# A change to a kernel

A Trainium2 kernel in raw Bass. Each change is traced through the code before it is run; then its result is given, and at the end why.

## The inputs

From the reference program:

~~~python
D_MODEL = 1024
BATCH = 1
SEQ = 1024
DEPTH = 1
DEC_BATCH = 8
DEC_SEQ = 4
PAST_LEN = 4096
PAGE_SIZE = 128
N_HEADS = 8
QK_NOPE = 64
QK_ROPE = 32
V_DIM = 64
Q_LORA = 384
KV_LORA = 256
CONV_DIM = 512
CONV_WIDTH = 31
D_FF = 2816
N_MEM = 256
MEM_HEADS = 4
MEM_HEAD_DIM = D_MODEL // MEM_HEADS
ROPE_BASE = 10000.0
EPS = 1e-6
QUERY_BLOCK = 128
NEG_INF = -1e30
ATTN_SCALE = (QK_NOPE + QK_ROPE) ** -0.5
MEM_SCALE = MEM_HEAD_DIM ** -0.5
D_IN = Q_LORA + KV_LORA + QK_ROPE + 2 * CONV_DIM
D_MIX = N_HEADS * V_DIM + CONV_DIM
kernel_name = 'hymba_mla_conformer_macaron_decoder_step'
~~~

The reference program's inputs, by name, type and shape:

~~~text
x_prompt: float32 [1, 1024, 1024]
x_sample: float32 [8, 4, 1024]
mem_prompt: float32 [1, 256, 1024]
cache_kv_latent: float32 [1, 320, 128, 256]
cache_k_rope: float32 [1, 320, 128, 32]
state_conv: float32 [1, 8, 30, 512]
cache_mem_k: float32 [1, 8, 256, 4, 256]
cache_mem_v: float32 [1, 8, 256, 4, 256]
page_table: int32 [8, 32]
ffn1_norm: float32 [1, 1024]
ffn1_w_gate: float32 [1, 1024, 2816]
ffn1_w_up: float32 [1, 1024, 2816]
ffn1_w_down: float32 [1, 2816, 1024]
mix_norm: float32 [1, 1024]
w_in: float32 [1, 1024, 1696]
q_norm: float32 [1, 384]
w_q_up: float32 [1, 384, 768]
kv_norm: float32 [1, 256]
w_k_up: float32 [1, 256, 8, 64]
w_v_up: float32 [1, 256, 8, 64]
conv_w: float32 [1, 31, 512]
conv_b: float32 [1, 512]
conv_ln_g: float32 [1, 512]
conv_ln_b: float32 [1, 512]
w_out: float32 [1, 1024, 1024]
cross_norm: float32 [1, 1024]
mem_norm: float32 [1, 1024]
w_cq: float32 [1, 1024, 1024]
w_mk: float32 [1, 1024, 1024]
w_mv: float32 [1, 1024, 1024]
w_co: float32 [1, 1024, 1024]
ffn2_norm: float32 [1, 1024]
ffn2_w_gate: float32 [1, 1024, 2816]
ffn2_w_up: float32 [1, 1024, 2816]
ffn2_w_down: float32 [1, 2816, 1024]
final_norm: float32 [1024]
~~~

## The kernel

This version passes the check below. Parts that the changes do not touch are left out, as marked.

~~~python
from contextlib import ExitStack
import numpy as np
import concourse.bass as bass
from concourse import mybir
F32 = mybir.dt.float32
F32R = mybir.dt.float32r
I32 = mybir.dt.int32
ALU = mybir.AluOpType
ACT = mybir.ActivationFunctionType
AX_X = mybir.AxisListType.X
P = 128
D_MODEL = 1024
SEQ = 1024
DEC_BATCH = 8
# ... lines 15 to 17 left out
N_HEADS = 8
# ... lines 19 to 21 left out
V_DIM = 64
Q_LORA = 384
KV_LORA = 256
CONV_DIM = 512
CONV_WIDTH = 31
D_FF = 2816
N_MEM = 256
# ... lines 29 to 34 left out
MEM_SCALE = MEM_HEAD_DIM ** -0.5
NS = DEC_BATCH * DEC_SEQ
T = SEQ + NS
NTT = 3
TT = T // NTT
KC = D_MODEL // P
QT = SEQ // P
# ... lines 42 to 49 left out
HALVES = N_PAGES // HALF_PAGES
UNITS = DEC_BATCH * HALVES
SLOTS = 5
US = PAST + SEQ + DEC_BATCH * (PAST + DEC_SEQ)
U_S0 = PAST + SEQ
# ... lines 55 to 64 stand in the diff
G_FFN1, G_MIX, G_CROSS, G_MEM, G_FFN2, G_FINAL = (8 * i for i in range(6))
G_Q = 48
G_KV = 51
G_CONVB = 53
G_LNG = 57
G_LNB = 61
N_G = 65
C_IDENT = 0
# ... lines 73 to 79 left out
C_ROW = C_FOLD + P
C_COS = -(-(C_ROW + 1) // 8) * 8
# ... lines 82 to 112 left out
        self.eng, self.sem, self.base, self.n, self.stack = eng, sem, 0, 0, []
# ... lines 114 to 125 left out
def hybrid_layer(nc, a, o):
    ctx = ExitStack()
    with ctx:
        base0 = -(-nc.sbuf_base // 32) * 32
        limit = nc.sbuf_usable_end
        def at(name, shape, off, dt=F32):
            size = 4
            for s in shape[1:]:
                size *= s
            assert off + size <= limit, (name, off, size, limit)
            return nc.alloc_sbuf_tensor_at(name, shape, dt, offset=off)
# ... lines 137 to 144 left out
        x_off = cur[0]
        x_res = put("x_res", [P, KC, T])
        raw_off = cur[0]
        w_raw = put("w_raw", [P, 2, 1024])
        w_hi = put("w_hi", [P, 2, 1024], F32R)
# ... lines 150 to 152 left out
        const_off = cur[0]
        const = put("const", [P, N_C])
        gains = put("gains", [P, N_G])
        conv_w = put("conv_w", [P, 4, CONV_WIDTH])
        epsc = put("epsc", [P, 1])
        rows = put("rows", [P, UNITS], I32)
        small_off = cur[0]
        small = put("small", [P, 64])
# ... lines 161 to 164 left out
        rest = cur[0]
        ident = const[:, C_IDENT:C_IDENT + P]
        ones = const[:, C_ONES:C_ONES + P]
        h_hi = at("h_hi", [P, KC, T], rest, F32R)
        h_lo = at("h_lo", [P, KC, T], rest + 4 * KC * T, F32R)
        h_end = rest + 8 * KC * T
# ... lines 171 to 175 left out
        vrows = at("vrows", [N_G, P], h_end + 8192)
        cwrows = at("cwrows", [CONV_WIDTH, CONV_DIM], h_end + 8192 + 512)
        y_out = at("y_out", [P, 2, D_MODEL], rest)
        def norm_tiles(tag, off):
            sz = 4 * TT
            return dict(sq=at("sq" + tag, [P, 4, TT], off), xn=at("xn" + tag, [P, 4, TT], off + 4 * sz),
                        rt=at("rt" + tag, [P, 2, TT], off + 8 * sz), rs=at("rs" + tag, [P, 2, TT], off + 10 * sz))
        def late_tiles(tag, squares, factors, sums, roots):
            return dict(sq=at("sq" + tag, [P, NTT, TT], squares), rs=at("rs" + tag, [P, NTT, TT], factors),
                        acc=at("acc" + tag, [P, NTT, TT], sums), rt=at("rt" + tag, [P, 2, TT], roots))
# ... lines 186 to 190 left out
        o_off = (limit - 4 * 9 * 512) // 32 * 32
        uy_off = o_off - 4 * 5 * US
        uy_off = uy_off // 32 * 32
        o_nat = at("o_nat", [P, QT + 1, N_HEADS * V_DIM], o_off)
        nt_mix = norm_tiles("_mix", o_off)
        uy = at("uy", [P, 5, US], uy_off)
# ... lines 197 to 223 left out
        kr_off = rest + SLOT
        c_off = [rest] + [kr_off + 8 * ROW_KEYS * QK_ROPE + n * SLOT for n in range(SLOTS - 1)]
        c_nat = [at("c_nat%d" % n, [P, ROW_KEYS, KV_LORA], off) for n, off in enumerate(c_off)]
        kr_nat = at("kr_nat", [P, 2, ROW_KEYS * QK_ROPE], kr_off)
        wk_raw = at("wk_raw", [P, 2, 1024], hi_off)[:, :, 512:1024]
        wk_t = at("wk_t", [QK_NOPE, N_HEADS, KV_LORA], c_off[4])
# ... lines 230 to 274 stand in the diff
        cs = at("cs", [NS, 2, MEM_HEADS * N_MEM], rest + 40960)
        cp_t = at("cp_t", [P, 8, NS], rest + 49152)
        ps = ctx.enter_context(nc.psum_tensor("ps", [P, 8, 512], F32))
        sems = {}
        def sem(name):
            if name not in sems:
                sems[name] = ctx.enter_context(nc.semaphore(name))
# ... lines 282 to 291 stand in the diff
        def product(pe, out, slot, c0, m, hi, lo, start, stop, first_of_unit=False):
            mm = pe.matmul(out, w_hi[:, slot, c0:c0 + m], hi, start=start, stop=False)
            if first_of_unit:
                mm.then_inc(w_used, 1)
            pe.matmul(out, w_hi[:, slot, c0:c0 + m], lo, start=False, stop=False)
            return pe.matmul(out, w_lo[:, slot, c0:c0 + m], hi, start=False, stop=stop)
        gains_in_d, pages_in, aux_landed, rows_done = (
# ... lines 299 to 307 left out
        kv_stored, cs_stored, mkv_stored = sem("kv_stored"), sem("cs_stored"), sem("mkv_stored")
# ... lines 309 to 317 left out
        x_moved, ropes_in, wq_split = sem("x_kept_and_back"), sem("ropes_in"), sem("wq_split")
        x_keep = nc.dram_tensor("x_keep", (P, KC * T), F32, kind="Internal").ap()
        (wkt_pe, wkt_act, ql_mm, ql_done, turned_pe, turned_act, turned_dve, sc_mm, mx_done, mx_mm, nmr_done, nmb_done,
         dexp_done, dpt_mm, dpt_act, dpt_dve, dsums, pv_done, ob_done, ot_mm, ol_done, cvs) = (
            sem(n) for n in ("wkt_pe", "wkt_act", "ql_mm", "ql_done", "keys_turned", "keys_taken_act", "keys_taken_dve",
# ... lines 323 to 334 stand in the diff
            sem(n) for n in ("ckt_pe", "ckt_act", "ckt_dve", "csc_mm", "cnm", "cexp", "cpn", "cpt_pe", "cpt_act",
                             "cpv_done", "cacc", "coh_pe", "coh_act", "coh_dve", "yt_pe", "y_act"))
        chain = sem("dve_chain")
        steps = Steps(nc.vector, chain)
        SETS = [(t, range(h0, h0 + n)) for t in range(QT) for n in [4 if t < 2 else 2 if t < 4 else 1]
                for h0 in range(0, N_HEADS, n)]
# ... lines 341 to 378 left out
        CONV_TOTAL = 4 * (CONV_WIDTH + 1)
        TURNS = 9
        ACT_TURNS = (0, 2, 3, 5, 6, 8)
        TURN_OF = [(0, 0), (0, 1), (0, 2), (0, 3), None, (1, 0), (1, 1), (1, 2), (1, 3)]
        def key_turn_taken(h, i):
            on_act = sum(x <= i for x in ACT_TURNS)
            if i in ACT_TURNS:
                return turned_act, len(ACT_TURNS) * h + on_act
            return turned_dve, (TURNS - len(ACT_TURNS)) * h + i + 1 - on_act
# ... lines 388 to 411 left out
            def split_all(self):
                return self.split_done(len(self.tiles) - 1)
# ... lines 414 to 441 left out
            def pe(self, pe):
                for tt, (c0, w) in enumerate(self.tiles):
                    if tt >= 2:
                        pe.wait_ge(self.s_rt, self.ot + tt - 1)
                    for k in range(self.n):
                        i = tt * self.n + k
                        pe.wait_ge(self.s_sq, self.of + i + 1)
                        pe.matmul(ps[:, 6 + tt % 2, 0:w], ones, self.nt["sq"][:, i % 4, 0:w],
                                  start=(k == 0), stop=(k == self.n - 1)).then_inc(self.s_ms, 1)
# ... lines 451 to 500 left out
            def split_all(self):
                return self.split_done(NTT - 1)
# ... lines 503 to 541 left out
            def root(self, act, tt):
                act.wait_ge(self.s_ms, self.of + KC * (tt + 1))
                if tt >= 2:
                    act.wait_ge(self.s_rs, self.ot + tt - 1)
                act.activation(self.nt["rt"][:, tt % 2, :], ps[:, 6 + tt % 2, 0:TT], ACT.Sqrt, bias=epsc[:, 0:1],
                               scale=1.0 / D_MODEL).then_inc(self.s_rt, 1)
            def recip(self, dve, tt):
                dve.wait_ge(self.s_rt, self.ot + tt + 1)
                dve.reciprocal(self.rs[:, tt, :], self.nt["rt"][:, tt % 2, :]).then_inc(self.s_rs, 1)
# ... lines 551 to 568 left out
            def act(self, act, ready, roots=True):
                for s, v in ready:
                    act.wait_ge(s, v)
                self.splits(lambda tt, k: self.high(act, tt, k), (lambda tt: self.root(act, tt)) if roots else None)
            def dve(self, dve, recips=True):
                self.splits(lambda tt, k: self.low(dve, tt, k), (lambda tt: self.recip(dve, tt)) if recips else None)
# ... lines 575 to 714 left out
        def linear_loads(sp, u0, w, kc, n_units, cols):
            wr = w.rearrange("(k p) f -> p k f", p=P)
            with sp.Fori(0, n_units // 2) as m:
                for s in range(2):
                    sp.wait_ge(w_split, u0 + 2 * m + s - 1)
                    sp.dma_start(w_raw[:, s, 0:kc * cols].rearrange("p (k f) -> p k f", k=kc),
                                 wr[:, :, bass.ds((2 * m + s) * cols, cols)]).then_inc(w_landed[s], 16)
        class Linear:
            mm_done, taken = sem("linear_mm"), sem("linear_taken")
# ... lines 724 to 726 left out
            def pe(self, pe):
                with pe.Fori(0, KC // 2) as m:
                    for s in range(2):
                        pe.wait_ge(w_split, self.u0 + 2 * m + s + 1)
                        for tt in range(NTT):
                            for ready, value in self.h_ready(tt):
                                pe.wait_ge(ready, value)
                            pe.wait_ge(self.taken, self.o + NTT * (2 * m + s) + tt + 1)
                            for k in range(KC):
                                mm = product(pe, ps[:, NTT * s + tt, 0:TT], s, k * P, P,
# ... lines 737 to 747 stand in the diff
                            x = x_res[:, bass.ds(2 * m + s, 1), tt * TT:(tt + 1) * TT]
                            dve.tensor_tensor(x, x, ps[:, NTT * s + tt:NTT * s + tt + 1, 0:TT],
# ... lines 750 to 755 stand in the diff
                        for tt in range(NTT):
                            act.wait_ge(self.taken, self.o + 2 * NTT + NTT * (2 * m + s) + tt + 1)
                            self.nxt.square(act, 2 * m + s, tt)
        ffn1_n, mix_n = LateNorm(G_FFN1, nt_ffn), LateNorm(G_MIX, nt_ffn)
        ffn1 = FFN(0, 0, ffn1_n, mix_n, a["ffn1_w_gate"][0], a["ffn1_w_up"][0], a["ffn1_w_down"][0], [])
        z_dve, z_mm, gate_rs = sem("z_dve"), sem("z_mm"), sem("conv_gate_scaled")
        kv_n = Norm(2, KV_LORA, G_KV, TILES, nt_mix, lambda k, c0, w: z[:, 3 + k, c0:c0 + w],
                    lambda k, c0, w: ckv_hi[:, k, c0:c0 + w], lambda k, c0, w: ckv_lo[:, k, c0:c0 + w],
                    inplace=lambda k, c0, w: z[:, 3 + k, c0:c0 + w], pool_low=True)
        q_n = Norm(3, Q_LORA, G_Q, TILES, nt_mix, lambda k, c0, w: z[:, k, c0:c0 + w],
# ... lines 766 to 775 stand in the diff
        ffn2 = FFN(1, U_FFN2, ffn2_n, fin_n, a["ffn2_w_gate"][0], a["ffn2_w_up"][0], a["ffn2_w_down"][0],
                   [(w_co.taken, w_co.TOTAL)])
        TOK = [(t * P, P) for t in range(QT)] + [(SEQ, NS)]
# ... lines 779 to 781 left out
        def _(sp):
            sp.dma_start(const[:, :], a["const"]).then_inc(const_in, 16)
            for i, (c0, w) in enumerate(TOK):
                if i >= 2:
                    sp.wait_ge(xt_done, 2 * (i - 1))
                src = a["x_prompt"][0, c0:c0 + w, :] if i < QT else a["x_sample"].rearrange("b t d -> (b t) d")
# ... lines 788 to 836 left out
            sp.wait_ge(ropes_in, 16 * N_HEADS)
            for r in range(2):
                sp.wait_ge(rope_done, NTT * (r + 1))
                for n in range(4):
# ... lines 841 to 857 stand in the diff
                sp.dma_start(ck[:, b, :, :], a["cache_mem_k"][0, b].rearrange("(t p) h d -> p t (h d)", p=P)).then_inc(ck_landed[b], 16)
                sp.dma_start(cv[:, b, :, :], a["cache_mem_v"][0, b].rearrange("(t p) h d -> p t (h d)", p=P)).then_inc(cv_landed[b], 16)
            with sp.Fori(1, DEC_BATCH // 2) as i:
                for half in range(2):
                    sp.wait_ge(ckt_pe, 4 * (2 * i + half - 1))
                    sp.dma_start(ck[:, half, :, :], a["cache_mem_k"][0, bass.ds(2 * i + half, 1)].rearrange("a (t p) h d -> p (a t) (h d)", p=P)).then_inc(ck_landed[half], 16)
# ... lines 864 to 867 left out
            for i, (c0, w) in enumerate(TOK):
                sp.wait_ge(y_act, 2 * (i + 1))
                dst = o[0][0, c0:c0 + w, :] if i < QT else o[1].rearrange("b t d -> (b t) d")
# ... lines 871 to 877 left out
        def _(pool):
            pool.memset(epsc[:, :], EPS).then_inc(eps_in, 1)
            def split(m, s, first=False, w=1024):
                n = 2 * m + s
                pool.wait_ge(w_landed[s], 16 * (m + 1))
                if not first:
                    wait_apart(pool, w_used, n)
                pool.tensor_copy(w_hi[:, s, 0:w], w_raw[:, s, 0:w]).then_inc(w_hi_done, 1)
                low_part(m, s, w)
            def low_part(m, s, w=1024):
                pool.wait_ge(w_hi_done, 2 * m + s + 1)
                pool.tensor_tensor(w_lo[:, s, 0:w], w_raw[:, s, 0:w], w_hi[:, s, 0:w].bitcast(F32),
                                   ALU.subtract).then_inc(w_split, 1)
# ... lines 891 to 912 left out
            for h in range(UNITS):
# ... lines 914 to 919 left out
                elif h >= SLOTS:
                    pool.wait_ge(pv_done, h - SLOTS + 1)
                index = bass.IndirectOffsetOnAxis(ap=rows[:, h:h + 1], axis=0)
                pool.indirect_dma_start(c_nat[slot(h)[0]][:, :, :].rearrange("p k c -> p (k c)"), None, c_rows, index)\
                    .then_inc(c_in[slot(h)[0]], 16)
                if h >= 2:
# ... lines 926 to 938 stand in the diff
        def _(pe):
            pe.wait_ge(const_in, 16)
            for i, (c0, w) in enumerate(TOK):
                pe.wait_ge(x_landed[i % 2], 16 * (i // 2 + 1))
                for b, ev in ((0, xt_act), (1, xt_dve)):
                    if i >= 2:
                        pe.wait_ge(ev, i - 1)
                    for k in range(4):
                        f0 = (4 * b + k) * P
                        mm = pe.transpose(ps[:, 2 * (i % 2) + b, k * P:k * P + w], x_in[0:w, i % 2, f0:f0 + P],
# ... lines 949 to 959 stand in the diff
            with pe.Fori(0, 3) as m:
                for s in range(2):
                    pe.wait_ge(w_split, U_WIN + 2 * m + s + 1)
# ... lines 963 to 1224 left out
            mm.then_inc(ql_mm, 1)
            pe.wait_ge(ql_done, 7)
            for b in range(DEC_BATCH):
                out = ps[0:NS, 6, b * NS:(b + 1) * NS]
                pe.matmul(out, q_rows[:, 0, b, :], c_s[:, 0, :], start=True, stop=False)
                pe.matmul(out, q_rows[:, 1, b, :], c_s[:, 1, :], start=False, stop=False)
# ... lines 1231 to 1260 stand in the diff
                    pe.wait_ge(lmu, tt - 1)
                for k in range(4):
                    mm = pe.matmul(ps[:, 4 + tt % 2, 0:w], ones, uy[:, k, c0:c0 + w], start=(k == 0), stop=(k == 3))
                mm.then_inc(lm_mm, 1)
            def ln_variances(tt):
                c0, w = TILES[tt]
                if tt >= 2:
                    pe.wait_ge(lrt, tt - 1)
                for k in range(4):
# ... lines 1270 to 1309 stand in the diff
                for s in range(2):
                    pe.wait_ge(w_split, U_CQ + 2 * h + s + 1)
                    for tt in range(NTT):
                        pe.wait_ge(*cross_n.split_done(tt))
                        for k in range(KC):
                            mm = product(pe, ps[:, NTT * s + tt, 0:TT], s, k * P, P, h_hi[:, k, tt * TT:(tt + 1) * TT],
# ... lines 1316 to 1415 left out
        def _(act):
# ... lines 1417 to 1511 left out
            def d_exp(b, d):
# ... lines 1513 to 1516 left out
                if d < 2:
                    rows, out, src = P, p_soft[:, d * 512:(d + 1) * 512], ps[:, 4 + d, :]
                else:
                    rows, out, src = NS, p_soft[0:NS, 1024:1024 + NS], s_new[:, b, :]
                act.activation(out, src, ACT.Exp, bias=d_stat[0:rows, 1, b:b + 1], scale=1.0,
                               accum_out=d_sum[0:rows, b, d:d + 1]).then_inc(dexp_done, 1)
            def d_probs(b):
                act.wait_ge(dpt_mm, 3 * b + 2)
                if b:
# ... lines 1526 to 1531 stand in the diff
                    act.wait_ge(wkt_pe, 4)
                for i in ACT_TURNS:
                    if h < UNITS:
                        keys_taken(h, i)
                    if h % 2 == 0 and 2 <= h <= UNITS and i >= 5:
# ... lines 1537 to 1548 stand in the diff
                if tt >= 2:
                    act.wait_ge(lsub, 4 * (tt - 1))
                act.activation(ln_mu[:, tt % 2, 0:w], ps[:, 4 + tt % 2, 0:w], ACT.Copy, scale=1.0 / CONV_DIM).then_inc(lmu, 1)
                for k in range(4):
                    act.wait_ge(lsub, 4 * tt + k + 1)
                    if tt >= 1:
                        act.wait_ge(lv_mm, 4 * (tt - 1) + k + 1)
                    act.activation(ln_sq[:, k, 0:w], uy[:, k, c0:c0 + w], ACT.Square).then_inc(lsq, 1)
            def ln_root(tt):
                c0, w = TILES[tt]
                act.wait_ge(lv_mm, 4 * (tt + 1))
                if tt >= 2:
                    act.wait_ge(lsc, 5 * (tt - 1))
                act.activation(ln_rt[:, tt % 2, 0:w], ps[:, 6 + tt % 2, 0:w], ACT.Sqrt, bias=epsc[:, 0:1],
                               scale=1.0 / CONV_DIM).then_inc(lrt, 1)
            def ln_silus(tt):
# ... lines 1565 to 1616 stand in the diff
                    if t >= 2:
                        act.wait_ge(xt_pe, QT * h + t - 1)
                    act.activation(xp[:, t % 2, :], ps[:, t % 2, 0:N_MEM], ACT.Exp, bias=stat(1, t),
                                   scale=MEM_SCALE, accum_out=stat(2, t)).then_inc(xexp, 1)
# ... lines 1621 to 1675 left out
        def _(dve):
            ffn1_n.start(dve)
            for i, (c0, w) in enumerate(TOK):
                dve.wait_ge(xt_done, 2 * i + 2)
                dve.tensor_copy(x_res[:, 4:8, c0:c0 + w],
# ... lines 1681 to 1689 stand in the diff
            steps.mark(dve.memset(kr_s[:, :], 0.0))
            dve.wait_ge(gains_in, 2)
            ffn1.dve(dve)
            dve.nop().then_inc(z_dve, 2 * NTT)
            dve.nop().then_inc(u_mul, 4)
            dve.nop().then_inc(gate_rs, NTT)
# ... lines 1696 to 1878 left out
            for h in range(UNITS + 3):
# ... lines 1880 to 1885 left out
                for i in range(TURNS):
# ... lines 1887 to 1895 left out
                    if h % 2 == 1 and 3 <= h <= UNITS + 1:
                        b = (h - 3) // 2
                        if i == 1:
# ... lines 1899 to 1904 stand in the diff
                        dve.tensor_copy(q_rp[32 * j:32 * j + NS, :, j, :, :], ps[32 * j:32 * j + NS, 5, 0:N_HEADS * NS].rearrange(
                            "p (h b t) -> p b h t", h=N_HEADS, b=DEC_BATCH)).then_inc(ql_done, 1)
                    dve.wait_ge(ql_mm, 2)
                    for k in range(2):
                        dve.tensor_copy(q_lat[:, k, :, :, :], ps[:, 4, k * 256:(k + 1) * 256].rearrange(
                            "p (h b t) -> p b h t", h=N_HEADS, b=DEC_BATCH)).then_inc(ql_done, 1)
                    dve.wait_ge(ql_mm, 3)
                    steps.mark(dve.tensor_tensor(s_new[:, :, :], ps[0:NS, 6, 0:DEC_BATCH * NS].rearrange("p (b n) -> p b n", b=DEC_BATCH),
# ... lines 1913 to 1915 left out
                    steps.mark(dve.tensor_reduce(d_mx[0:NS, :, 2:3], s_new[:, :, :], AX_X, ALU.max))
                    steps.wait()
# ... lines 1918 to 1929 stand in the diff
                for k in range(4):
                    x = uy[:, k, c0:c0 + w]
                    dve.tensor_tensor(x, x, ln_mu[:, tt % 2, 0:w], ALU.subtract).then_inc(lsub, 1)
            def ln_scaled(tt):
                c0, w = TILES[tt]
                dve.wait_ge(lrt, tt + 1)
                dve.reciprocal(ln_rs[:, tt % 2, 0:w], ln_rt[:, tt % 2, 0:w]).then_inc(lsc, 1)
                dve.wait_ge(lsc, 5 * tt + 1)
                for k in range(4):
                    x = uy[:, k, c0:c0 + w]
                    dve.tensor_tensor(x, x, ln_rs[:, tt % 2, 0:w], ALU.mult).then_inc(lsc, 1)
            def ln_low(tt):
# ... lines 1942 to 1963 stand in the diff
                for s in range(2):
                    for tt in range(NTT):
                        dve.wait_ge(xq_mm, 2 * NTT * h + NTT * s + tt + 1)
                        dve.tensor_tensor(xq_h[:, s, tt * TT:(tt + 1) * TT], ps[:, NTT * s + tt, 0:TT], cross_n.rs[:, tt, :],
                                          ALU.mult).then_inc(xq_dve, 1)
# ... lines 1969 to 2056 left out
def kernel(**inputs):
# ... lines 2058 to 2066 left out
    a["const"] = nc.dram_tensor("in_const", (P, N_C), F32, kind="ExternalInput").ap()
# ... lines 2068 to 2071 left out
~~~

## The check

Each version is built for the chip and then run in the instruction-level simulator with its race detector on. The run must end, and the outputs must be finite and agree with the reference within bounds. A version can fail by a data race, a semaphore race, a deadlock, NaN or inf, wrong values, a read of memory that it has not written, or a refusal by the build. The simulator fills memory that was never written with NaN and refuses most reads of bytes that still belong to an earlier tile.

## Change 1, to the kernel above

~~~diff
--- before.py
+++ after.py
@@ -55,10 +55,10 @@
 U_FFN = 2 * FF_CHUNKS + KC * FF_ROUNDS * len(FF_GROUPS)
 U_WIN = U_FFN
 U_KV = U_WIN + 14
-U_OUT = U_KV + 2
-U_MK = U_OUT + KC
-U_MV = U_MK + KC
-U_CQ = U_MV + KC
+U_MV = U_KV + 2
+U_MK = U_MV + KC
+U_OUT = U_MK + KC
+U_CQ = U_OUT + KC
 U_CO = U_CQ + KC
 U_FFN2 = U_CO + KC
 U_ALL = U_FFN2 + U_FFN
@@ -230,45 +230,42 @@
         wv_raw = at("wv_raw", [P, 2, N_HEADS * V_DIM], c_off[1])
         ql_off = c_off[SLOTS - 1] + SLOT
         q_lat = at("q_lat", [P, 2, DEC_BATCH, N_HEADS, DEC_SEQ], ql_off)
-        o_lat = at("o_lat", [P, 2, N_HEADS, NS], ql_off + 2048)
-        o_b = at("o_b", [P, KV_LORA], ql_off + 4096)
-        s_new = at("s_new", [NS, DEC_BATCH, NS], ql_off + 5120)
-        nm_row = at("nm_row", [1, 4, NS], ql_off + 6144)
-        m_row = at("m_row", [1, NS], ql_off + 6656)
-        p_new = at("p_new", [P, NS], ql_off + 6784)
-        d_mx = at("d_mx", [P, DEC_BATCH, 3], ql_off + 6912)
-        d_sum = at("d_sum", [P, DEC_BATCH, 3], ql_off + 7008)
-        d_stat = at("d_stat", [P, 4, DEC_BATCH], ql_off + 7104)
+        o_lat = at("o_lat", [P, 2, N_HEADS, NS], ql_off + 5184)
+        o_b = at("o_b", [P, KV_LORA], ql_off + 4160)
+        s_new = at("s_new", [NS, DEC_BATCH, NS], ql_off + 2048)
+        nm_row = at("nm_row", [1, 4, NS], ql_off + 3072)
+        m_row = at("m_row", [1, NS], ql_off + 3584)
+        p_new = at("p_new", [P, NS], ql_off + 3712)
+        d_mx = at("d_mx", [P, DEC_BATCH, 3], ql_off + 3840)
+        d_sum = at("d_sum", [P, DEC_BATCH, 3], ql_off + 3936)
+        d_stat = at("d_stat", [P, 4, DEC_BATCH], ql_off + 4032)
         assert ql_off + 7232 <= uy_off, (ql_off + 7232, uy_off)
         c_t = at("c_t", [P, 2, 4, 512], raw_off)
         kr_t = at("kr_t", [P, 512], raw_off + 16384)
         p_tr = at("p_tr", [P, 2, 512], raw_off + 18432)
         p_soft = at("p_soft", [P, T], const_off + 4 * C_COS)
         q_rp = at("q_rp", [P, DEC_BATCH, 4, N_HEADS, DEC_SEQ], const_off + 4 * C_SIN)
-        ln_off = h_end
-        ln_mu = at("ln_mu", [P, 2, TT], ln_off)
-        ln_sq = at("ln_sq", [P, 4, TT], ln_off + 8 * TT)
-        ln_rt = at("ln_rt", [P, 2, TT], ln_off + 24 * TT)
-        ln_rs = at("ln_rs", [P, 2, TT], ln_off + 32 * TT)
-        ln_y = at("ln_y", [P, 4, TT], ln_off + 40 * TT)
-        assert ln_off + 56 * TT <= uy_off
         mk_t = at("mk_t", [P, KC, N_MEM], h_end)
         mv_n = at("mv_n", [P, 2, D_MODEL], h_end + 8192)
+        ln_sq = at("ln_sq", [P, 4, TT], h_end + 16384)
+        assert h_end + 16384 + 16 * TT <= uy_off
+        ln_mu = at("ln_mu", [P, 2, TT], const_off + 4 * C_COS)
+        ln_rt = at("ln_rt", [P, 2, TT], const_off + 4 * C_COS + 8 * TT)
+        ln_rs = at("ln_rs", [P, 2, TT], const_off + 4 * C_COS + 16 * TT)
+        mem_in = at("mem_in", [P, 2, D_MODEL], x_off)
+        mv_t = at("mv_t", [P, KC, N_MEM], x_off)
+        mem_sq = at("mem_sq", [P, 2, D_MODEL], x_off + 8 * T)
+        mn_hi = at("mn_hi", [P, KC, N_MEM], x_off + 8 * T, F32R)
+        mn_lo = at("mn_lo", [P, KC, N_MEM], x_off + 8 * T + 8192, F32R)
+        mk_n = at("mk_n", [P, 2, D_MODEL], o_off)
         xq_h = at("xq_h", [P, 2, T], h_end + 16384)
         xo_off = h_end + 16384 + 8 * T
         xo = at("xo", [P, QT + 1, D_MODEL], xo_off)
-        mem_in = at("mem_in", [P, 2, D_MODEL], xo_off)
-        mn_hi = at("mn_hi", [P, KC, N_MEM], rest, F32R)
-        mn_lo = at("mn_lo", [P, KC, N_MEM], rest + 8192, F32R)
-        mem_t = at("mem_t", [P, KC, N_MEM], rest + 16384)
-        mv_t = at("mv_t", [P, KC, N_MEM], rest + 24576)
-        mk_n = at("mk_n", [P, 2, D_MODEL], rest + 32768)
-        nt_x = norm_tiles("_x", xo_off + 8192)
         xt_off = xo_off + 4 * 9 * D_MODEL
         xp = at("xp", [P, 2, N_MEM], xt_off)
         xpt = at("xpt", [P, 2, 2, P], xt_off + 2048)
         xq_s = at("xq_s", [P, KC, NS], xt_off + 4096)
-        nt_cross = late_tiles("_cross", h_end, xt_off + 5120, h_end + 20 * TT, h_end + 12 * TT)
+        nt_cross = late_tiles("_cross", xo_off, xt_off + 5120, xo_off + 12 * TT, xo_off + 24 * TT)
         ck = at("ck", [P, 2, 2, D_MODEL], rest)
         cv = at("cv", [P, 2, 2, D_MODEL], rest + 16384)
         ck_t = at("ck_t", [P, KC, N_MEM], rest + 32768)
@@ -282,10 +279,10 @@
             return sems[name]
         w_landed = [sem("w_landed0"), sem("w_landed1")]
         w_hi_done, w_split, w_used = sem("w_hi_done"), sem("w_split"), sem("w_used")
-        const_in, setup_ps, gains_in = sem("const_in"), sem("setup_ps"), sem("gains_in")
+        const_in, gains_in = sem("const_in"), sem("gains_in")
         eps_in = sem("eps_in")
         x_landed = [sem("x_landed0"), sem("x_landed1")]
-        xt_done, xt_act, xt_dve = sem("xt_done"), sem("xt_act"), sem("xt_dve")
+        xt_done, xt_act, xt_dve = sem("xt_done_and_setup_ps"), sem("xt_act"), sem("xt_dve")
         def wait_apart(eng, s, value):
             eng.wait_ge(s, value)
             eng.nop(nofuse=True)
@@ -323,12 +320,12 @@
                              "scores_mm", "maxima", "maxima_turned_and_spread", "row_maxima", "biases", "dexp_done",
                              "dp_turned", "dp_taken_act", "dp_taken_dve", "dsums_and_recips", "dpv_done",
                              "o_scaled", "o_folded", "ol_done", "conv_steps"))
-        (vup_mm, vup_done, mixh_pe, mixh_act, mixh_dve, lm_mm, lmu, lsub, lsq, lv_mm, lrt, lsc, lsilu, lhi, ln_lo) = (
-            sem(n) for n in ("vup_mm", "vup_done", "mixh_pe", "mixh_act", "mixh_dve", "ln_mean_mm", "ln_mu", "ln_sub",
+        (vup_done, mixh_pe, mixh_act, mixh_dve, lm_mm, lmu, lsub, lsq, lv_mm, lrt, lsc, lsilu, lhi, ln_lo) = (
+            sem(n) for n in ("vup_done", "vup_mm_and_mixh_pe", "mixh_act", "mixh_dve", "ln_mean_mm", "ln_mu", "ln_sub",
                              "ln_sq", "ln_var_mm", "ln_rt", "ln_scaled", "ln_silu", "ln_hi", "ln_lo"))
-        (memt_pe, memt_act, mkv_mm, mkv_ev, mkvt_pe, mkvt_act, xq_mm, xq_dve, xqs_done, xs_mm, xnm, xexp, xt_pe,
+        (memt_pe, memt_act, memt_dve, mem_normed, x_back, mkv_mm, mkv_ev, mkvt_act, xq_mm, xq_dve, xqs_done, xs_mm, xnm, xexp, xt_pe,
          xt_ev, xpv, xo_done) = (
-            sem(n) for n in ("memt_pe", "memt_act", "mkv_mm", "mkv_ev", "mkvt_pe", "mkvt_act", "xq_mm",
+            sem(n) for n in ("memt_and_mkvt_pe", "memt_act", "memt_dve", "mem_normed", "x_back", "mkv_mm", "mkv_ev", "mkvt_act", "xq_mm",
                              "xq_dve", "xqs_done", "xs_mm", "xnm", "xexp", "xt_pe", "xt_ev", "xpv", "xo_done"))
         (ckt_pe, ckt_act, ckt_dve, csc_mm, cnm, cexp, cpn, cpt_pe, cpt_act, cpv_done, cacc, coh_pe, coh_act, coh_dve,
          yt_pe, y_act) = (
@@ -737,11 +734,11 @@
                                              h_hi[:, k, tt * TT:(tt + 1) * TT], h_lo[:, k, tt * TT:(tt + 1) * TT],
                                              k == 0, k == KC - 1, tt == 0 and k == 0)
                             mm.then_inc(self.mm_done, 1)
-            def dve(self, dve):
+            def dve(self, dve, rest_in=()):
                 self.nxt.start(dve)
                 if self.nth == 0:
                     dve.nop().then_inc(self.taken, 2 * NTT)
-                with dve.Fori(0, KC // 2) as m:
+                def added(m):
                     for s in range(2):
                         for tt in range(NTT):
                             dve.wait_ge(self.mm_done, self.o + NTT * (2 * m + s) + tt + 1)
@@ -750,6 +747,11 @@
                                               ALU.add).then_inc(self.taken, 1)
                         for tt in range(NTT):
                             self.nxt.add(dve, 2 * m + s, tt)
+                added(0)
+                for landed, value in rest_in:
+                    dve.wait_ge(landed, value)
+                with dve.Fori(1, KC // 2) as m:
+                    added(m)
             def act(self, act):
                 with act.Fori(0, KC // 2) as m:
                     for s in range(2):
@@ -766,10 +768,7 @@
                    lambda k, c0, w: cq_hi[:, k, c0:c0 + w], lambda k, c0, w: cq_lo[:, k, c0:c0 + w],
                    inplace=lambda k, c0, w: z[:, k, c0:c0 + w], pool_low=True)
         cross_n = LateNorm(G_CROSS, nt_cross, split=False)
-        w_out = Linear(0, U_OUT, lambda tt: [(mixh_dve, QT + 1), (ln_lo, 4 * (tt + 1))], cross_n)
-        mem_n = Norm(KC, D_MODEL, G_MEM, [(0, N_MEM)], nt_x, lambda k, c0, w: mem_t[:, k, c0:c0 + w],
-                     lambda k, c0, w: mn_hi[:, k, c0:c0 + w], lambda k, c0, w: mn_lo[:, k, c0:c0 + w],
-                     ready=[(memt_act, 4)])
+        w_out = Linear(0, U_OUT, lambda tt: [(mixh_dve, QT + 1), (ln_lo, 4 * (tt + 1)), ((mkv_ev, mkvt_act, mkvt_act)[tt], (8, 7, 8)[tt])], cross_n)
         cross_n.splits_follow()
         ffn2_n, fin_n = LateNorm(G_FFN2, nt_ffn), LateNorm(G_FINAL, nt_ffn)
         w_co = Linear(1, U_CO, lambda tt: [(coh_dve, 2 * (QT + 1))], ffn2_n)
@@ -841,17 +840,14 @@
                     sp.dma_start(q_all[QK_NOPE:QK, 4 * r + n, :], qr_raw[n * QK_ROPE:(n + 1) * QK_ROPE, r, :]).then_inc(ropes_in, 16)
             sp.wait_ge(v_mm, QT)
             sp.dma_start(wk_raw, a["w_k_up"][0].rearrange("(k p) h d -> p k (h d)", p=P)).then_inc(aux_landed, 16)
-            sp.wait_ge(pv_done, UNITS // 2)
-            sp.dma_start(x_res[:, :, :].rearrange("p k t -> p (k t)"), x_keep).then_inc(x_moved, 16)
+            sp.wait_ge(ql_mm, 3)
+            sp.dma_start(mem_in[:, :, :], a["mem_prompt"][0].rearrange("(t p) d -> p t d", p=P)).then_inc(aux_landed, 16)
             sp.wait_ge(pv_done, UNITS - SLOTS + 1)
             sp.dma_start(wv_raw[:, :, :], a["w_v_up"][0].rearrange("(k p) h d -> p k (h d)", p=P)).then_inc(aux_landed, 16)
             sp.wait_ge(sc_mm, UNITS)
+            linear_loads(sp, U_MV, a["w_mv"][0], KC, KC, P)
+            linear_loads(sp, U_MK, a["w_mk"][0], KC, KC, P)
             linear_loads(sp, U_OUT, a["w_out"][0], KC, KC, P)
-            sp.wait_ge(ln_lo, NTT * 4)
-            sp.wait_ge(mixh_pe, QT + 1)
-            sp.dma_start(mem_in[:, :, :], a["mem_prompt"][0].rearrange("(t p) d -> p t d", p=P)).then_inc(aux_landed, 16)
-            linear_loads(sp, U_MK, a["w_mk"][0], KC, KC, P)
-            linear_loads(sp, U_MV, a["w_mv"][0], KC, KC, P)
             linear_loads(sp, U_CQ, a["w_cq"][0], KC, KC, P)
             sp.wait_ge(xq_mm, MEM_HEADS * 2 * NTT)
             for b in range(2):
@@ -926,13 +922,7 @@
                     pool.wait_ge(turned_pe, TURNS * (h - 2) + 5)
                 pool.indirect_dma_start(kr_nat[:, h % 2, :], None, kr_rows, index).then_inc(kr_in[h % 2], 16)
             pool.wait_ge(pv_done, UNITS)
-            with pool.Fori(U_OUT // 2, U_MK // 2 + 1) as m:
-                split(m, 0)
-                split(m, 1)
-            with pool.Fori(U_MK // 2 + 1, U_CQ // 2) as m:
-                low_part(m, 0)
-                low_part(m, 1)
-            with pool.Fori(U_CQ // 2, U_ALL // 2) as m:
+            with pool.Fori(U_MV // 2, U_ALL // 2) as m:
                 split(m, 0)
                 split(m, 1)
         @block.tensor
@@ -949,11 +939,11 @@
                                           ident[0:w, 0:w])
                     mm.then_inc(xt_done, 1)
             pe.wait_ge(gains_in_d, 16 * 12)
-            pe.transpose(ps[:, 7, 0:N_G], vrows[:, :], ident[0:N_G, 0:N_G]).then_inc(setup_ps, 1)
+            pe.transpose(ps[:, 7, 0:N_G], vrows[:, :], ident[0:N_G, 0:N_G]).then_inc(xt_done, 1)
             for k in range(4):
                 mm = pe.transpose(ps[:, 6, k * 32:k * 32 + CONV_WIDTH], cwrows[:, k * P:(k + 1) * P],
                                   ident[0:CONV_WIDTH, 0:CONV_WIDTH])
-            mm.then_inc(setup_ps, 1)
+            mm.then_inc(xt_done, 1)
             pe.wait_ge(gains_in, 2)
             ffn1.pe(pe)
             mix_n.sums(pe)
@@ -1231,30 +1221,24 @@
                 mm = pe.matmul(out, qr_rows[:, b, 0, :], kr_s[:, :], start=False, stop=True)
             mm.then_inc(ql_mm, 1)
             d_scores(0)
+            def mem_turned(i):
+                pe.wait_ge(mem_normed, 6)
+                for k in range(4):
+                    f0 = (4 * (i % 2) + k) * P
+                    mm = pe.transpose(ps[:, i, k * P:(k + 1) * P], mem_in[:, i // 2, f0:f0 + P], ident)
+                mm.then_inc(memt_pe, 1)
             for h in range(1, UNITS + 3):
+                if h == UNITS:
+                    pe.wait_ge(*key_turn_taken(UNITS - 1, TURNS - 1))
+                    pe.wait_ge(*key_turn_taken(UNITS - 1, TURNS - 2))
+                    for i in range(4):
+                        mem_turned(i)
                 for i in range(TURNS):
                     if h < UNITS:
                         keys_turned(h, i)
                     d_after(h, i)
                 if h < UNITS:
                     d_scores(h)
-            pe.wait_ge(aux_landed, 16 * 3)
-            pe.wait_ge(ol_done, 2 * DEC_BATCH)
-            for h in range(N_HEADS):
-                for k in range(2):
-                    mm = pe.matmul(ps[0:NS, 0, h * V_DIM:(h + 1) * V_DIM], o_lat[:, k, h, :],
-                                   wv_raw[:, k, h * V_DIM:(h + 1) * V_DIM], start=(k == 0), stop=(k == 1))
-            mm.then_inc(vup_mm, 1)
-            for i, (c0, w) in enumerate(TOK):
-                if i == QT:
-                    pe.wait_ge(vup_done, 1)
-                if i >= 2:
-                    pe.wait_ge(mixh_dve, i - 1)
-                for k in range(4):
-                    mm = pe.transpose(ps[:, 1 + i % 2, k * P:k * P + w], o_nat[0:w, i, k * P:(k + 1) * P],
-                                      ident[0:w, 0:w])
-                mm.then_inc(mixh_pe, 1)
-            pe.wait_ge(cvs, CONV_TOTAL)
             def ln_means(tt):
                 c0, w = TILES[tt]
                 if tt >= 2:
@@ -1270,40 +1254,72 @@
                     pe.wait_ge(lsq, 4 * tt + k + 1)
                     pe.matmul(ps[:, 6 + tt % 2, 0:w], ones, ln_sq[:, k, 0:w], start=(k == 0),
                               stop=(k == 3)).then_inc(lv_mm, 1)
+            def values_up():
+                pe.wait_ge(aux_landed, 16 * 4)
+                pe.wait_ge(memt_dve, 4 * 3)
+                pe.wait_ge(ol_done, 2 * DEC_BATCH)
+                for h in range(N_HEADS):
+                    for k in range(2):
+                        mm = pe.matmul(ps[0:NS, 1, h * V_DIM:(h + 1) * V_DIM], o_lat[:, k, h, :],
+                                       wv_raw[:, k, h * V_DIM:(h + 1) * V_DIM], start=(k == 0), stop=(k == 1))
+                mm.then_inc(mixh_pe, 1)
+            def heads_turned(i):
+                c0, w = TOK[i]
+                if i == 0:
+                    pe.wait_ge(vup_done, 1)
+                if i >= 2:
+                    pe.wait_ge(mixh_dve, i - 1)
+                for k in range(4):
+                    mm = pe.transpose(ps[:, 1 + i % 2, k * P:k * P + w], o_nat[0:w, i, k * P:(k + 1) * P],
+                                      ident[0:w, 0:w])
+                mm.then_inc(mixh_pe, 1)
+            def mem_product(u):
+                p, n = u // 2, u % 2
+                pe.wait_ge(w_split, U_MV + u + 1)
+                if p >= 2 and n == 0:
+                    pe.wait_ge(mkv_ev, p - 1)
+                for k in range(KC):
+                    mm = product(pe, ps[:, 3 * (p % 2), n * N_MEM:(n + 1) * N_MEM], n, k * P, P, mn_hi[:, k, :], mn_lo[:, k, :],
+                                 k == 0, k == KC - 1, k == 0)
+                if n:
+                    mm.then_inc(mkv_mm, 1)
+            def mem_back(i):
+                t, q = i // 2 % 2, i % 2
+                if i == 0:
+                    pe.wait_ge(mixh_dve, QT + 1)
+                if i >= 2:
+                    pe.wait_ge(mkvt_act, i - 1)
+                for k in range(4):
+                    mm = pe.transpose(ps[:, 1 + i % 2, k * P:(k + 1) * P], (mv_t, mk_t)[i // 4][:, 4 * q + k, t * P:(t + 1) * P], ident)
+                mm.then_inc(memt_pe, 1)
+            pe.wait_ge(cvs, CONV_TOTAL)
+            pe.wait_ge(dexp_done, 3 * DEC_BATCH)
             ln_means(0)
-            for tt in range(NTT):
-                if tt + 1 < NTT:
-                    ln_means(tt + 1)
-                ln_variances(tt)
+            ln_means(1)
+            values_up()
+            for i in range(QT + 1):
+                heads_turned(i)
+            pe.wait_ge(memt_dve, 4 * 4)
+            for u in range(4):
+                mem_product(u)
+            ln_variances(0)
+            mem_product(4)
+            mem_product(5)
+            ln_variances(1)
+            ln_means(2)
+            mem_product(6)
+            mem_product(7)
+            ln_variances(2)
+            pe.wait_ge(mkv_ev, 4)
+            for i in range(4):
+                mem_back(i)
+            for u in range(8, 16):
+                mem_product(u)
+            pe.wait_ge(mkv_ev, 8)
+            for i in range(4, 8):
+                mem_back(i)
             w_out.pe(pe)
             cross_n.sums(pe)
-            pe.wait_ge(w_out.taken, w_out.TOTAL)
-            pe.wait_ge(aux_landed, 16 * 4)
-            for t in range(2):
-                for q in range(2):
-                    for k in range(4):
-                        f0 = (4 * q + k) * P
-                        mm = pe.transpose(ps[:, 2 * t + q, k * P:(k + 1) * P], mem_in[:, t, f0:f0 + P], ident)
-                    mm.then_inc(memt_pe, 1)
-            mem_n.pe(pe)
-            pe.wait_ge(*mem_n.split_all())
-            with pe.Fori(0, KC) as m:
-                for s in range(2):
-                    pe.wait_ge(w_split, U_MK + 2 * m + s + 1)
-                    pe.wait_ge(mkv_ev, 2 * m + s + 1)
-                    for k in range(KC):
-                        mm = product(pe, ps[:, s, 0:N_MEM], s, k * P, P, mn_hi[:, k, :], mn_lo[:, k, :], k == 0,
-                                     k == KC - 1, k == 0)
-                    mm.then_inc(mkv_mm, 1)
-            pe.wait_ge(mkv_ev, 2 + 2 * KC)
-            for i in range(8):
-                src = (mk_t, mv_t)[i // 4]
-                t, q = i // 2 % 2, i % 2
-                if i >= 6:
-                    pe.wait_ge(mkvt_act, i - 5)
-                for k in range(4):
-                    mm = pe.transpose(ps[:, i % 6, k * P:(k + 1) * P], src[:, 4 * q + k, t * P:(t + 1) * P], ident)
-                mm.then_inc(mkvt_pe, 1)
             pe.wait_ge(mkvt_act, 8)
             with pe.Fori(0, MEM_HEADS) as h:
                 pe.wait_ge(xo_done, QT * (h + 1))
@@ -1526,6 +1542,13 @@
                     act.wait_ge(pv_done, 2 * b - 1)
                 act.activation(p_tr[:, 0, :], ps[:, 6, :], ACT.Copy).then_inc(dpt_act, 1)
             for h in range(UNITS + 3):
+                if h == 4:
+                    act.wait_ge(aux_landed, 16 * 3)
+                    for t in range(2):
+                        act.activation(mem_sq[:, t, :], mem_in[:, t, :], ACT.Square, accum_out=small[:, t:t + 1]).then_inc(mem_normed, 1)
+                    act.wait_ge(mem_normed, 2)
+                    act.activation(small[:, 2:4], small[:, 0:2], ACT.Sqrt, bias=epsc[:, 0:1],
+                                   scale=1.0 / D_MODEL).then_inc(mem_normed, 1)
                 if 1 <= h < UNITS:
                     act.wait_ge(sc_mm, h)
                 if h == 0:
@@ -1537,12 +1560,26 @@
                         d_exp(h // 2 - 1, {5: 0, 6: 1, 8: 2}[i])
                     if h % 2 == 1 and 3 <= h <= UNITS + 1 and i == 3:
                         d_probs((h - 3) // 2)
-            act.wait_ge(ol_done, 2 * DEC_BATCH)
-            for i, (c0, w) in enumerate(TOK):
-                act.wait_ge(mixh_pe, i + 1)
+            for i in range(4):
+                act.wait_ge(memt_pe, i + 1)
+                for k in range(4):
+                    f = 4 * (i % 2) + k
+                    act.activation(mn_hi[:, f, (i // 2) * P:(i // 2 + 1) * P], ps[:, i, k * P:(k + 1) * P], ACT.Copy,
+                                   scale=gains[:, G_MEM + f:G_MEM + f + 1]).then_inc(memt_act, 1)
+            def heads_high(i):
+                c0, w = TOK[i]
+                act.wait_ge(mixh_pe, i + 2)
                 act.activation(h_hi[:, 0:4, c0:c0 + w],
                                ps[:, 1 + i % 2, :].rearrange("p (k n) -> p k n", k=4)[:, :, 0:w],
                                ACT.Copy).then_inc(mixh_act, 1)
+            def mem_taken(p):
+                act.wait_ge(mkv_mm, p + 1)
+                act.activation((mv_t, mk_t)[p // 4][:, 2 * (p % 4):2 * (p % 4) + 2, :],
+                               ps[:, 3 * (p % 2), :].rearrange("p (u n) -> p u n", u=2), ACT.Copy).then_inc(mkv_ev, 1)
+            def mem_natural(i):
+                t, q = i // 2 % 2, i % 2
+                act.wait_ge(memt_pe, 5 + i)
+                act.activation((mv_n, mk_n)[i // 4][:, t, q * 512:(q + 1) * 512], ps[:, 1 + i % 2, :], ACT.Copy).then_inc(mkvt_act, 1)
             def ln_squares(tt):
                 c0, w = TILES[tt]
                 act.wait_ge(lm_mm, tt + 1)
@@ -1565,52 +1602,44 @@
                 c0, w = TILES[tt]
                 for k in range(4):
                     act.wait_ge(lsc, 5 * tt + k + 2)
-                    if tt >= 1:
-                        act.wait_ge(ln_lo, 4 * (tt - 1) + k + 1)
-                    act.activation(ln_y[:, k, 0:w], uy[:, k, c0:c0 + w], ACT.Silu, bias=gains[:, G_LNB + k:G_LNB + k + 1],
+                    x = uy[:, k, c0:c0 + w]
+                    act.activation(x, x, ACT.Silu, bias=gains[:, G_LNB + k:G_LNB + k + 1],
                                    scale=gains[:, G_LNG + k:G_LNG + k + 1]).then_inc(lsilu, 1)
                 for k in range(4):
                     act.wait_ge(lsilu, 4 * tt + k + 1)
-                    act.activation(h_hi[:, 4 + k, c0:c0 + w], ln_y[:, k, 0:w], ACT.Copy).then_inc(lhi, 1)
+                    act.activation(h_hi[:, 4 + k, c0:c0 + w], uy[:, k, c0:c0 + w], ACT.Copy).then_inc(lhi, 1)
+            act.wait_ge(pv_done, UNITS)
             ln_squares(0)
-            for tt in range(NTT):
-                ln_root(tt)
-                if tt + 1 < NTT:
-                    ln_squares(tt + 1)
-                ln_silus(tt)
-            w_out.act(act)
-            for tt in range(NTT):
-                cross_n.root(act, tt)
+            for i in range(QT + 1):
+                heads_high(i)
+            mem_taken(0)
+            ln_root(0)
+            ln_squares(1)
+            mem_taken(1)
+            ln_silus(0)
+            ln_root(1)
+            mem_taken(2)
+            ln_squares(2)
+            ln_silus(1)
+            mem_taken(3)
+            ln_root(2)
             for i in range(4):
-                act.wait_ge(memt_pe, i + 1)
-                act.activation(mem_t[:, 4 * (i % 2):4 * (i % 2) + 4, (i // 2) * P:(i // 2 + 1) * P],
-                               ps[:, i, :].rearrange("p (k n) -> p k n", k=4), ACT.Copy).then_inc(memt_act, 1)
-            mem_n.act(act)
-            act.nop().then_inc(mkv_ev, 2)
-            def mkv_unit(dst, u0, m, s, more):
-                act.wait_ge(mkv_mm, u0 + 2 * m + s + 1)
-                act.activation(dst[:, bass.ds(2 * m + s, 1), :], ps[:, s:s + 1, 0:N_MEM], ACT.Copy).then_inc(mkv_ev, 1)
-                if more:
-                    n = U_MK + u0 + 2 * m + s + 2
-                    act.wait_ge(w_landed[s], 16 * ((U_MK + u0) // 2 + m + 2))
-                    wait_apart(act, w_used, n)
-                    act.activation(w_hi[:, s, :], w_raw[:, s, :], ACT.Copy).then_inc(w_hi_done, 1)
-            with act.Fori(0, KC // 2) as m:
-                for s in range(2):
-                    mkv_unit(mk_t, 0, m, s, True)
-            with act.Fori(0, KC // 2 - 1) as m:
-                for s in range(2):
-                    mkv_unit(mv_t, KC, m, s, True)
-            for s in range(2):
-                mkv_unit(mv_t, KC, KC // 2 - 1, s, False)
-            for i in range(8):
-                act.wait_ge(mkvt_pe, i + 1)
-                t, q = i // 2 % 2, i % 2
-                act.activation((mk_n, mv_n)[i // 4][:, t, q * 512:(q + 1) * 512], ps[:, i % 6, :], ACT.Copy).then_inc(mkvt_act, 1)
+                mem_natural(i)
+            act.wait_ge(mkvt_act, 4)
+            x_flat, halfway = x_res[:, :, :].rearrange("p k t -> p (k t)"), 2 * T
+            act.dma_start(x_flat[:, 0:halfway], x_keep[:, 0:halfway]).then_inc(x_moved, 16)
+            act.dma_start(o[6][0, 0].rearrange("(t p) h d -> p t (h d)", p=P), mv_n[:, :, :]).then_inc(mkv_stored, 16)
+            ln_silus(2)
+            for p in range(4, 8):
+                mem_taken(p)
+            act.wait_ge(mkv_ev, 8)
+            act.dma_start(x_flat[:, halfway:], x_keep[:, halfway:]).then_inc(x_back, 16)
+            for i in range(4, 8):
+                mem_natural(i)
             act.wait_ge(mkvt_act, 8)
             act.dma_start(o[5][0, 0].rearrange("(t p) h d -> p t (h d)", p=P), mk_n[:, :, :]).then_inc(mkv_stored, 16)
-            act.dma_start(o[6][0, 0].rearrange("(t p) h d -> p t (h d)", p=P), mv_n[:, :, :]).then_inc(mkv_stored, 16)
-            cross_n.act(act, [(w_out.taken, w_out.TOTAL), (mkvt_act, 8), (mkv_stored, 32)], roots=False)
+            w_out.act(act)
+            cross_n.act(act, [(w_out.taken, w_out.TOTAL)])
             with act.Fori(0, MEM_HEADS) as h:
                 def x_exps(t):
                     act.wait_ge(xnm, QT * h + t + 1)
@@ -1681,9 +1710,9 @@
                                 ps[:, 2 * (i % 2) + 1, :].rearrange("p (k n) -> p k n", k=4)[:, :, 0:w]).then_inc(xt_dve, 1)
                 if i in LAST_TOK:
                     ffn1_n.first_sums(dve, LAST_TOK.index(i))
-            dve.wait_ge(setup_ps, 1)
+            dve.wait_ge(xt_done, 2 * (QT + 1) + 1)
             dve.tensor_copy(gains[:, :], ps[:, 7, 0:N_G]).then_inc(gains_in, 1)
-            dve.wait_ge(setup_ps, 2)
+            dve.wait_ge(xt_done, 2 * (QT + 1) + 2)
             dve.tensor_copy(conv_w[:, :, :], ps[:, 6, 0:P].rearrange("p (k n) -> p k n", k=4)[:, :, 0:CONV_WIDTH])\
                .then_inc(gains_in, 1)
             steps.mark(dve.memset(c_snat[:, :], 0.0))
@@ -1899,6 +1928,13 @@
                             d_recips(b)
                         if i == 5:
                             d_probs(b)
+                if h == 5:
+                    dve.wait_ge(mem_normed, 3)
+                    dve.reciprocal(small[:, 4:6], small[:, 2:4]).then_inc(mem_normed, 1)
+                    dve.wait_ge(mem_normed, 4)
+                    for t in range(2):
+                        dve.tensor_scalar(mem_in[:, t, :], mem_in[:, t, :], small[:, 4 + t:5 + t], None,
+                                          ALU.mult).then_inc(mem_normed, 1)
                 if h == 0:
                     dve.wait_ge(ql_mm, 1)
                     for j in range(4):
@@ -1918,12 +1954,13 @@
                 if h < UNITS + 1:
                     conv_steps(2 if h == UNITS else 1)
             conv_steps(CONV_TOTAL)
-            dve.wait_ge(vup_mm, 1)
-            dve.tensor_copy(o_nat[0:NS, QT, :], ps[0:NS, 0, :]).then_inc(vup_done, 1)
-            for i, (c0, w) in enumerate(TOK):
-                dve.wait_ge(mixh_act, i + 1)
-                dve.tensor_tensor(h_lo[:, 0:4, c0:c0 + w], ps[:, 1 + i % 2, :].rearrange("p (k n) -> p k n", k=4)[:, :, 0:w],
-                                  h_hi[:, 0:4, c0:c0 + w].bitcast(F32), ALU.subtract).then_inc(mixh_dve, 1)
+            for i in range(4):
+                dve.wait_ge(memt_act, 4 * (i + 1))
+                for k in range(4):
+                    f, cols = 4 * (i % 2) + k, slice((i // 2) * P, (i // 2 + 1) * P)
+                    dve.scalar_tensor_tensor(out=mn_lo[:, f, cols], in0=ps[:, i, k * P:(k + 1) * P],
+                                             scalar=gains[:, G_MEM + f:G_MEM + f + 1], in1=mn_hi[:, f, cols].bitcast(F32),
+                                             op0=ALU.mult, op1=ALU.subtract).then_inc(memt_dve, 1)
             def ln_centred(tt):
                 c0, w = TILES[tt]
                 dve.wait_ge(lmu, tt + 1)
@@ -1942,22 +1979,27 @@
                 c0, w = TILES[tt]
                 for k in range(4):
                     dve.wait_ge(lhi, 4 * tt + k + 1)
-                    dve.tensor_tensor(h_lo[:, 4 + k, c0:c0 + w], ln_y[:, k, 0:w], h_hi[:, 4 + k, c0:c0 + w].bitcast(F32),
+                    dve.tensor_tensor(h_lo[:, 4 + k, c0:c0 + w], uy[:, k, c0:c0 + w], h_hi[:, 4 + k, c0:c0 + w].bitcast(F32),
                                       ALU.subtract).then_inc(ln_lo, 1)
             ln_centred(0)
+            dve.wait_ge(mixh_pe, 1)
+            dve.tensor_copy(o_nat[0:NS, QT, :], ps[0:NS, 1, :]).then_inc(vup_done, 1)
+            for i, (c0, w) in enumerate(TOK):
+                dve.wait_ge(mixh_act, i + 1)
+                dve.tensor_tensor(h_lo[:, 0:4, c0:c0 + w], ps[:, 1 + i % 2, :].rearrange("p (k n) -> p k n", k=4)[:, :, 0:w],
+                                  h_hi[:, 0:4, c0:c0 + w].bitcast(F32), ALU.subtract).then_inc(mixh_dve, 1)
             for tt in range(NTT):
                 ln_scaled(tt)
                 if tt + 1 < NTT:
                     ln_centred(tt + 1)
                 ln_low(tt)
             dve.wait_ge(x_moved, 32)
-            w_out.dve(dve)
-            for tt in range(NTT):
-                cross_n.recip(dve, tt)
-            mem_n.dve(dve)
+            dve.wait_ge(ln_lo, 4 * NTT)
+            w_out.dve(dve, [(x_back, 16)])
             dve.nop().then_inc(xo_done, QT)
-            cross_n.dve(dve, recips=False)
+            cross_n.dve(dve)
             dve.nop().then_inc(cacc, 2)
+            dve.wait_ge(mkv_stored, 32)
             steps.mark(dve.memset(xo[0:NS, QT, :], 0.0))
             with dve.Fori(0, MEM_HEADS) as h:
                 steps.enter(h, 2 * QT)
~~~

### Trace

**Step 1. Hunks in order.**
- Unit numbers: order becomes MV, MK, OUT, CQ.
- Addresses: the `ql_off` tiles are permuted; `ln_mu/ln_rt/ln_rs` move to the cos/sin bytes, `ln_sq` to `h_end+16384`; `mem_in`, `mv_t`, `mem_sq`, `mn_hi`, `mn_lo` go into `x_res`, `mk_n` to `o_off`, `nt_cross` to `xo_off`.
- Semaphores: `setup_ps` joins `xt_done`, `vup_mm` joins `mixh_pe`, `mkvt_pe` joins `memt_pe`; `memt_dve`, `mem_normed`, `x_back` are new.
- `Linear.dve`: trip 0 is peeled, with a `rest_in` wait after it.
- `w_out` gains bank waits; `mem_n` goes.
- SP: `mem_in` loads after `ql_mm` 3; weights in the new order.
- Pool: one split loop.
- PE, ACT, DVE: memory norm inside decode; memory products mixed with the layer norm; x returns in two parts from ACT.

**Step 2. Units.** U_KV+2 is even, so `mem_product(u)` using slot `n = u % 2` matches `split(m, s)`. The loads run w_mv, w_mk, w_out; PE waits U_MV+1 … U_MV+16, then U_OUT. `(mv_t, mk_t)[p // 4]` gives p 0–3 to values. `w_used` rises once per unit (`k == 0`). Pool covers U_MV//2 to U_ALL//2, and ACT's copies into `w_hi` are removed, so no unit is split twice.

**Step 3. `xt_done`.** Nine token tiles give 18; setup gives 19 and 20. DVE waits 2·9+1 and 2·9+2. Closed.

**Step 4. `ql_off` bytes.** q_lat ends at 2048, s_new 3072, nm_row 3584, m_row 3712, p_new 3840, d_mx 3936, d_sum 4032, d_stat 4160, o_b 5184, o_lat 7232. There is no overlap and the old total holds. From the printed slot formulas, with a 16 KiB SLOT (ROW_KEYS = 16, implied by 4096 past keys in two halves over 128 partitions), ql_off = rest+86016 and h_end = rest+67584. Then `ln_sq` is rest+83968 to 89600, i.e. up to ql_off+3584: over q_lat, s_new, nm_row, and short of d_sum, o_b and o_lat. Can a decode reader still be live? ACT passes `act.wait_ge(pv_done, UNITS)` first; scores, maxima and exps all precede that. `o_lat`, needed later by `values_up`, lies outside.

**Step 5. `ln_mu/rt/rs`.** 24·352 = 8448 bytes, two rows of T floats. They replace p_soft and q_rp. ACT writes the first after pv_done 16; `ln_rs` follows `lrt`, which follows PE's variances. Both old readers are finished.

**Step 6. x region.** `mem_in` and `mv_t` fit in 8T = 8448 bytes; `mn_hi`/`mn_lo` end at 24832 < 33792. What earlier occupant of `x_res` is live at `ql_mm` 3? Those lines, and the wait on the x_keep store, are left out; no verdict can rest there.

**Step 7. `aux_landed`.** `mem_in` makes 48, `wv_raw` 64. Could wv increments satisfy ACT's wait for 48? SP issues wv after `pv_done` 12, which needs probabilities ACT makes at h beyond 4, after its wait at h = 4. So the two loads never overlap before that wait.

**Step 8. Memory norm.** The Squares give `mem_normed` 2, the Sqrt 3, DVE's reciprocal 4, the two in-place multiplies 6. DVE changes `mem_in` only after 3, so ACT's reads are over. PE waits 6. ACT at h = 4 needs only the load; DVE at h = 5 needs ACT at h = 4; there is no cycle.

**Step 9. Transposes at h == UNITS.** Banks 0–3 are rewritten. The waits for turns 8 (ACT) and 7 (DVE) of unit 15 are the last of each engine. Banks used by `d_after` in the tail are not printed. ACT copies with a gain per partition; DVE waits `memt_act` 4(i+1) before reading that bank, so the two engines stay on different banks. The `scalar_tensor_tensor` takes one PSUM tensor, one SBUF tensor and a [P,1] scalar: legal.

**Step 10. Early `ln_means` on banks 4, 5.** The old code waited `ol_done` first. Now `cvs` CONV_TOTAL comes after every decode instruction in DVE's program, and `dexp_done` 24 covers ACT's exps, the only printed ACT readers there. Banks 6 and 7 are touched only after `values_up` waits `ol_done`.

**Step 11. Deadlock trace.** PE: means 0, 1; `values_up` (`memt_dve` 12); heads; products 0–3; variances 0; products 4, 5 (`mkv_ev` 1); variances 1; means 2 (`lmu` 1); products 6, 7 (`mkv_ev` 2); variances 2.
ACT: squares 0; heads; taken 0; root 0; squares 1 (`lsub` 5–8 from DVE's `ln_centred(1)`, after `lrt` 1); taken 1; silus 0; root 1 (PE's product 4 had its `mkv_ev` 1); taken 2; squares 2; silus 1; taken 3; root 2.
DVE: `mn_lo`; centred 0; the vup copy; heads; then scaled 0, centred 1, low 0, scaled 1, centred 2, low 1. `lhi` 5 comes from silus 1, after squares 2, whose `lsub` 9 precedes low 1. Every wait is met.

**Step 12. `mixh_pe`, `memt_pe`.** vup is 1, heads i is i+2 (10 at the end). Mem turns are 1–4, `mem_back` 5–12; ACT waits `5 + i`. Reuse of banks 1 and 2 follows `mixh_dve` 9 and then `mkvt_act` i−1. Products on bank 0 and 3: p = 6 waits `mkv_ev` 5, which ACT gives after silus 2. Second groups in a bank start after the first is complete, so cleared bits lose nothing; the Trainium skill's PSUM page says only bits, not data, are cleared.

**Step 13. x return.** The first part (k 0, 1) is issued after `mkvt_act` 4, when `mv_t` is read out; the rest after `mkv_ev` 8, when mn_hi/lo are done. `added(0)` touches only k 0 and 1, after `x_moved` 32; k = 2 follows `x_back` 16. ACT's squares follow `taken`.

**Step 14. `w_out` banks.** tt 0 uses bank 0: `mkv_ev` 8. tt 1, bank 1, last used by i = 6: `mkvt_act` 7. tt 2: 8. Banks 3–5 are covered by those and `ln_lo`. This answers the new use exactly.

**Step 15. `nt_cross`, `mk_n`, `xo`.** xo_off = ql_off+6400 overlaps o_lat and uy. DVE waits `ln_lo` 12 before `nxt.start`, so uy is dead. `mk_n` replaces o_nat after ACT has waited `mixh_pe` 10. xo's memset follows `mkv_stored` 32. Rows of `xo` over sq/acc/rt come after sums and recips. PE's removed `w_out.taken` wait is carried by ACT's ready list and `split_done`.

**Step 16. Forecast.** No printed line yields a fault. The riskiest new access is the `mem_in` load into `x_res` at `ql_mm` 3, gated by `sp.wait_ge(ql_mm, 3)` but with the earlier occupants unseen; next is banks 4 and 5 before `ol_done`, closed for printed readers by `cvs` and `dexp_done`. The version is expected to pass.

Verdict before the run: it passes the check (chance of passing: 75 in 100).

### Result

The version passed the check. It also gave the right result on a Trainium2 chip.

## Why change 1 passed

A near version failed with a data race:

~~~text
RaceCondition: Single-core race (core 0)
WRITE(acc_cross_148) without proper synchronization with prior op READ(mv_n_130) that updates mkv_stored to 16, but this WRITE only waited on mkv_stored >= 0. The prior op is SDMA packets on HWDGE queue of Activation (qActDynamicHW) engines 0,1,2,3,4,5,6,7,8,9,10,11,12,13,14,15 (#15 on engine 0).
Prior Instruction I-10484 : ACT DMACopy out=[dt.float32@out_6_set:[[1024, 128], [131072, 2], [1, 1024]]] in=[dt.float32@mv_n_130_set:[[2048, 128], [1024, 2], [1, 1024]]] queue=qActDynamicHW mode=Copy oob_is_err=True cce_op=AluOpType.bypass single_packet=False ant_dge_precooked=True  update:S[mkv_stored]+=16
[cut]
~~~

From that version to this one:

~~~diff
--- before.py
+++ after.py
@@ -258,5 +258,5 @@
         mn_hi = at("mn_hi", [P, KC, N_MEM], x_off + 8 * T, F32R)
         mn_lo = at("mn_lo", [P, KC, N_MEM], x_off + 8 * T + 8192, F32R)
-        mk_n = at("mk_n", [P, 2, D_MODEL], uy_off)
+        mk_n = at("mk_n", [P, 2, D_MODEL], o_off)
         xq_h = at("xq_h", [P, 2, T], h_end + 16384)
         xo_off = h_end + 16384 + 8 * T
@@ -266,5 +266,5 @@
         xpt = at("xpt", [P, 2, 2, P], xt_off + 2048)
         xq_s = at("xq_s", [P, KC, NS], xt_off + 4096)
-        nt_cross = late_tiles("_cross", h_end, xt_off + 5120, h_end + 20 * TT, h_end + 12 * TT)
+        nt_cross = late_tiles("_cross", xo_off, xt_off + 5120, xo_off + 12 * TT, xo_off + 24 * TT)
         ck = at("ck", [P, 2, 2, D_MODEL], rest)
         cv = at("cv", [P, 2, 2, D_MODEL], rest + 16384)
@@ -769,5 +769,5 @@
                    inplace=lambda k, c0, w: z[:, k, c0:c0 + w], pool_low=True)
         cross_n = LateNorm(G_CROSS, nt_cross, split=False)
-        w_out = Linear(0, U_OUT, lambda tt: [(mixh_dve, QT + 1), (ln_lo, 4 * (tt + 1))], cross_n)
+        w_out = Linear(0, U_OUT, lambda tt: [(mixh_dve, QT + 1), (ln_lo, 4 * (tt + 1)), ((mkv_ev, mkvt_act, mkvt_act)[tt], (8, 7, 8)[tt])], cross_n)
         cross_n.splits_follow()
         ffn2_n, fin_n = LateNorm(G_FFN2, nt_ffn), LateNorm(G_FINAL, nt_ffn)
@@ -1635,5 +1635,4 @@
             act.wait_ge(mkv_ev, 8)
             act.dma_start(x_flat[:, halfway:], x_keep[:, halfway:]).then_inc(x_back, 16)
-            act.wait_ge(ln_lo, 4 * NTT)
             for i in range(4, 8):
                 mem_natural(i)
@@ -1996,8 +1995,10 @@
                 ln_low(tt)
             dve.wait_ge(x_moved, 32)
+            dve.wait_ge(ln_lo, 4 * NTT)
             w_out.dve(dve, [(x_back, 16)])
             dve.nop().then_inc(xo_done, QT)
             cross_n.dve(dve)
             dve.nop().then_inc(cacc, 2)
+            dve.wait_ge(mkv_stored, 32)
             steps.mark(dve.memset(xo[0:NS, QT, :], 0.0))
             with dve.Fori(0, MEM_HEADS) as h:
~~~

The near version broke at the scratch of `cross_n`. In the near version `acc` stood at `h_end + 20 * TT`: with TT = 352 it ran from h_end+7040 for 12·352 = 4224 bytes, to h_end+11264. `mv_n` holds h_end+8192 to h_end+16384, so 3072 bytes were shared. ACT's `dma_start` of `mv_n` into `o[6]` reads them and raises `mkv_stored`. The message names exactly this pair, WRITE(acc_cross_148) after READ(mv_n_130), with the write having waited only on mkv_stored >= 0.

The version that passed puts the scratch at `xo_off` = h_end+24832, above `mv_n`, so the store and the sums share no byte. The new place lies partly on `uy` and on `o_lat`. `dve.wait_ge(ln_lo, 4 * NTT)` before `w_out.dve` ends the reads of `uy`. For `o_lat`, DVE earlier waits `mixh_pe` 1, which its matmuls raise. `dve.wait_ge(mkv_stored, 32)` holds DVE's `memset` of `xo` and its later instructions until both stores are done.

The rule comes from the message, and the Trainium skill's DMA page supports it: only the full completion count says that all of a DMA's data has landed, and so that its source has been read. Whether the near version would go wrong on a chip is not run.

The trace in hindsight. The forecast was right. Step 15 decided it: it closes the `xo_off` scratch against `uy` with `ln_lo` 12 and the `xo` memset with `mkv_stored` 32. It names the overlap with `o_lat` but gives no wait for it; that wait is `mixh_pe` 1, above. It does not set the scratch against `mv_n` and its store, the pair that broke the near version. Step 6 rested on left-out lines about the earlier occupants of `x_res`, and step 9 on the unprinted banks of `d_after`. The pass shows the checker found no fault in either.

To carry over. When scratch tiles share addresses with a tile that a DMA is still storing out, compute both byte ranges and find the wait on the store's full count before the first overlapping write, or confirm that the ranges are disjoint.
